# A change to a kernel

A Trainium2 kernel in raw Bass. Each change is traced through the code before it is run; then its result is given, and at the end why.

## The inputs

From the reference program:

~~~python
D_MODEL = 1024
BATCH = 1
SEQ = 512
DEPTH = 1
CHUNK = 64
Q_BLOCK = 128
NORM_EPS = 1e-6
MASK_VALUE = -1e30
TINY = 1e-30
MIX_WIDTH = D_MODEL
HGRN_HEADS = 4
HGRN_WIDTH = MIX_WIDTH // 4
HGRN_KEY_DIM = HGRN_WIDTH // HGRN_HEADS
HGRN_VAL_DIM = HGRN_WIDTH // HGRN_HEADS
POOL_WINDOWS = (2, 4, 8, 16)
POOL_GROUPS = len(POOL_WINDOWS)
POOL_WIDTH = MIX_WIDTH // 4
POOL_GROUP_DIM = POOL_WIDTH // POOL_GROUPS
FOX_HEADS = 8
FOX_WIDTH = MIX_WIDTH // 2
FOX_HEAD_DIM = FOX_WIDTH // FOX_HEADS
IN_WIDTHS = (HGRN_WIDTH, HGRN_WIDTH, HGRN_WIDTH, HGRN_WIDTH,
             POOL_WIDTH, POOL_WIDTH,
             FOX_WIDTH, FOX_WIDTH, FOX_WIDTH, FOX_WIDTH, FOX_HEADS)
IN_WIDTH = int(sum(IN_WIDTHS))
IN_SPLIT_POINTS = tuple(int(v) for v in np.cumsum(IN_WIDTHS)[:-1])
RWKV_HEAD = 64
RWKV_HEADS = D_MODEL // RWKV_HEAD
RWKV_DIM = RWKV_HEADS * RWKV_HEAD
DECAY_LORA = 64
ICLR_LORA = 64
GATE_LORA = 160
GN_EPS = 64e-5
RWKV_COLS = sum(RWKV_SPLIT)
NSA_HEAD = 64
CONV_W = 3
def setup_inputs(seed=0):
    out = dict(first_inputs(seed))
    for name, value in second_inputs(seed + 1).items():
        if name != "x":
            out[name + "_2"] = value
    return out
def setup_inputs(seed=0):
    import zlib
    import numpy as np
    out = dict(_drawn_inputs(seed))
    spreads = {}
    factors = {'rwkv_a0_2': 2.791, 'rwkv_ln_b_2': 4.801, 'cmp_pos_k_2': 8.0, 'ffn_conv_b_2': 4.124}
    for name, (base, spread) in spreads.items():
        noise = np.random.default_rng([zlib.crc32(name.encode()), seed]).standard_normal(out[name].shape)
        drawn = base * np.exp(spread * noise) if base else spread * noise
        out[name] = __import__('jax').numpy.asarray(drawn.astype(out[name].dtype))
    for name, factor in factors.items():
        out[name] = (out[name] * factor).astype(out[name].dtype)
    return out
~~~

## The kernel

This version passes the check below. Parts that the changes do not touch are left out, as marked.

~~~python
import concourse.bass as bass
from concourse import mybir
from contextlib import ExitStack
FP32 = mybir.dt.float32
FP32R = mybir.dt.float32r
ALU = mybir.AluOpType
ACT = mybir.ActivationFunctionType
AX = mybir.AxisListType
P = 128
T = 512
TT = T // P
D = 1024
KT = D // P
DH = 64
EPS = 1e-6
TINY = 1e-30
BIG_NEG, BIG_POS, FAR = -1e30, 1e30, 1e32
BANKS, FEW_BANKS = 8, 6
FOX_HEADS = 8
RWKV_COLS = 3360
# ... lines 21 to 31 left out
    at = 0
# ... lines 33 to 56 left out
def build_program(nc, d, x_saved, out):
    with ExitStack() as ctx:
        sems = {}
        def sem(name):
            if name not in sems:
                sems[name] = ctx.enter_context(nc.semaphore(name))
            return sems[name]
# ... lines 64 to 67 left out
        stat = tensor("stat", 256)
# ... lines 69 to 77 left out
        def view(at, *dims, of=arena):
            n = words(dims)
            v = of[:, at:at + n]
            if len(dims) == 2:
                v = v.rearrange("p (a b) -> p a b", a=dims[0])
            elif len(dims) == 3:
                v = v.rearrange("p (a b c) -> p a b c", a=dims[0], b=dims[1])
            elif len(dims) == 4:
                v = v.rearrange("p (a b c e) -> p a b c e", a=dims[0], b=dims[1], c=dims[2])
            return v
# ... lines 88 to 99 left out
        def over(ap, n):
            return ap.unsqueeze(1).broadcast_to([P, n, ap.shape[1]])
        def along(ap, n):
            return ap.unsqueeze(2).broadcast_to([P, ap.shape[1], n])
        def across(col):
            return col.broadcast_to([P, DH])
        ident, head_ones = cst("ident"), cst("head_ones")
# ... lines 107 to 113 left out
        at = S0 + 4096
# ... lines 115 to 150 left out
        at = S0 + 4096
# ... lines 152 to 187 left out
        at = S0 + 4096
        q_n = view(at, KT, T)
# ... lines 190 to 193 left out
        v_s, v_w = view(at + 4096, TT, 256), view(at + 5120, TT, 256)
        at += 6144
        xk, xv = view(at, 4, T), view(at + 2048, 4, T)
        nsa_prob = view(at, 8, T)
        at += 4096
        gates, gl_w = view(at, TT, 3, 16), named("gate_w", at + 192, KT, 48, dtype=FP32)
        gl_hi, gl_lo = named("gate_w_hi", at + 576, KT, 48), named("gate_w_lo", at + 192, KT, 48)
        at += 960
        w1k, w1v = view(at, 16, P), view(at + 2048, 16, P)
        nsa_pt = view(at, 8, T)
        at += 4096
        w2k, w2v, pos_k, pos_v = view(at, DH), view(at + 64, DH), view(at + 128, 16), view(at + 144, 16)
        at += 160
        hb, hx, h2, hid_k, hid_v = (view(at, 2), view(at + 2, 124), view(at + 126, 124),
# ... lines 208 to 219 stand in the diff
        at += 2048
        assert at <= ARENA, at
        nsa_o = view(0, KT, T)
        nsa_two = c_sc[:, 0, 0:256].rearrange("p (b t) -> p b t", b=2)
        oa_hi, oa_lo = named("oa_hi", 0, KT, T), named("oa_lo", S0, KT, T)
        at = S0 + 12288
        sig_a, sig_b = view(at, 4, T), view(at + 2048, 4, T)
        m_t = named("m_t", at + 4096, KT, T, dtype=FP32)
        m_lo, m_hi = named("m_lo", at + 4096, KT, T), named("m_hi", at + 8192, KT, T)
# ... lines 229 to 234 left out
        at = S0 + 2 * FF_TILES * T
# ... lines 236 to 240 left out
        base = {}
        total = [0]
        def jobs(name, n):
            base[name] = total[0]
            total[0] += n
        def attention_jobs(name, quads, tables=False):
            order = {}
# ... lines 248 to 298 left out
        J = {}
        def job(*key):
            J[key] = total[0]
            total[0] += 1
# ... lines 303 to 306 left out
        for q in range(4):
# ... lines 308 to 339 left out
            for g in range(2):
                job(q, "mu", g, 1)
                job(q, "g", g)
            for g in range(2):
                job(q, "my", g, 1)
            for c in range(TT):
                job(q, "w", c)
            for g in range(2):
                for z in range(2):
                    job(q, "e", g, z)
            twice(q, "s")
            if q < 3:
# ... lines 352 to 362 stand in the diff
        jobs("n3", KT)
        jobs("ff", 44)
        jobs("y3", 8)
# ... lines 366 to 374 left out
        def ps(j):
            return bank[bank_use(j)[0]][:, :]
        def wait_full(eng, j):
            b, n = bank_use(j)
            eng.wait_ge(full[b], n + 1)
        def wait_read(eng, j):
            b, n = bank_use(j)
            eng.wait_ge(free[b], n + 1)
        def claim(pe, j):
            b, n = bank_use(j)
            if n:
                pe.wait_ge(free[b], n)
            elif b >= FEW_BANKS:
                pe.wait_ge(sem("hg_taken"), b - FEW_BANKS + 1)
# ... lines 389 to 391 left out
        pieces = []
        released = []
        piece_of = {}
# ... lines 395 to 408 left out
        def channels(job, *loads, apart=1):
            width = sum(src.shape[2] for _, src in loads)
            cuts = [(slice(0, KT), slice(a, min(a + P, width))) for a in range(0, width, P)]
            add_use(loads, KT, width, cuts, [("job", job + apart * n) for n in range(len(cuts))])
        def tokens(job, w, a, width, rows=D):
# ... lines 414 to 431 left out
        w1, w2 = d["w_in"], d["w_in_2"]
# ... lines 433 to 447 left out
        for q in range(4):
            for m, kind in ((1, "k"), (0, "r"), (2, "v")):
                channels(ra(q, kind), (0, cols(w2, 1024 * m + 256 * q, 1024 * m + 256 * q + 256)),
                         apart=ra(q, kind, 1) - ra(q, kind))
        nb = RWKV_COLS
        for n in range(2):
            channels(base["kcvc"] + 2 * n, (0, cols(w2, nb + 1024 + 256 * n, nb + 1280 + 256 * n)))
        for n in range(4):
            loads = []
            for x in range(2):
# ... lines 458 to 464 stand in the diff
        tokens(base["vw"], w2, nb + 2304, 256)
        zg = RWKV_COLS + NSA_COLS
        for hf in range(2):
            for m, (w, a) in enumerate(((w2, zg), (w2, zg + D), (d["w_branch_rwkv_2"], 0), (d["w_branch_nsa_2"], 0))):
                for n in range(2):
                    c0 = a + 512 * hf + 256 * n
                    channels(base["merge"] + 16 * hf + 4 * m + 2 * n, (0, cols(w, c0, c0 + 256)))
# ... lines 472 to 480 left out
        for n, loads in enumerate(uses):
# ... lines 482 to 491 left out
        def counter():
            count = [0]
            def join(eng):
                count[0] += 1
                eng.drain().then_inc(phase_done, 1)
                eng.wait_ge(phase_done, 4 * count[0])
# ... lines 498 to 500 left out
        def phase_loads(act, name, pairs):
            for dst, src in pairs:
                act.dma_start(dst, src).then_inc(sem("loaded_" + name), 16)
# ... lines 504 to 506 left out
        def have(eng, name, times=1):
            eng.wait_ge(sem("loaded_" + name), load_total[name] * times)
# ... lines 509 to 520 left out
        L_NSA = plan_loads("nsa", [(gl_w, cols(w2, RWKV_COLS + 2560, RWKV_COLS + 2608)),
# ... lines 522 to 538 left out
        def fox_quad(k):
            i, units = k % TT, []
            for tile in (2 * (k // TT), 2 * (k // TT) + 1):
                for x in range(2):
                    half, h = slice(x * DH, x * DH + DH), 2 * tile + x
# ... lines 544 to 546 left out
        def nsa_quad(k):
            p, i, units = k // TT, k % TT, []
            for keys, v in ((k_s, v_s), (k_w, v_w)):
                for x in range(2):
                    half, g = slice(x * DH, x * DH + DH), 2 * (p // 4) + x
# ... lines 552 to 568 left out
        def _(sp):
            for i in (0, 2, 1, 3):
                sp.dma_start(x_tok[:, i, :], d["x"][i * P:(i + 1) * P, :]).then_inc(x_in[i], 16)
            for n, loads in enumerate(uses):
                if n >= RAW_SLOTS:
                    wait_released(sp, [p for p in range(len(pieces)) if pieces[p][0] == n - RAW_SLOTS][-1])
# ... lines 575 to 581 left out
        def _(pe):
            join = counter()
            def mm(o, w, x, first=True, last=True):
                return pe.matmul(o, w, x, start=first, stop=last)
            def fill(j, ins):
                ins.then_inc(full[bank_use(j)[0]], 1)
            def transposes(j, tiles, width=P):
                claim(pe, j)
                for i, t in enumerate(tiles):
                    ins = pe.transpose(ps(j)[:, i * P:(i + 1) * P], t, ident)
                fill(j, ins)
            def mm3(o, w, x, first, last):
                mm(o, w[0], x[0], first, False)
                mm(o, w[0], x[1], False, False)
                return mm(o, w[1], x[0], False, last)
# ... lines 597 to 602 left out
            def to_channels(j, x):
                w = take_piece()
                claim(pe, j)
                for k in range(KT):
                    ins = mm3(ps(j)[0:w[0].shape[2], :], [v[:, k, :] for v in w], [v[:, k, :] for v in x],
                              k == 0, k == KT - 1)
                fill(j, ins)
            def to_tokens(j0, x, width, ready=None):
                k0, kt = 0, x[0].shape[1]
                while k0 < kt:
                    w = take_piece()
                    k1 = k0 + w[0].shape[1]
                    if ready:
                        pe.wait_ge(sem(ready), k1)
                    for i in range(TT):
                        if k0 == 0:
                            claim(pe, j0 + i)
                        for k in range(k0, k1):
                            ins = mm3(ps(j0 + i)[:, 0:width], [v[:, k, i * P:(i + 1) * P] for v in x],
                                      [v[:, k - k0, :] for v in w], k == 0, k == kt - 1)
                        if k1 == kt:
                            fill(j0 + i, ins)
                    if k1 < kt:
                        ins.then_inc(w_read, 1)
                    k0 = k1
# ... lines 628 to 632 left out
            def attend(name, between=()):
                order = base[name]
# ... lines 635 to 645 left out
                        ins = mm(ps(j)[:, at_:at_ + w], q, keys, True, name == "nsa")
# ... lines 647 to 659 left out
                for s in range(quads + 3):
# ... lines 661 to 669 left out
                    if s >= 3:
                        k = s - 3
                        j = order["V", k]
                        for b in range(2):
                            for n in turn_jobs(k, b):
                                wait_read(pe, order["T", k, n])
# ... lines 676 to 693 left out
            h_both = (h_hi, h_lo)
# ... lines 695 to 697 left out
            def level_products(i):
# ... lines 699 to 704 left out
                for pair in range(2):
# ... lines 706 to 708 left out
                    for m in range(4):
                        c, n = 2 * pair + m // 2, m % 2
                        for x in range(2):
                            half = slice(x * DH, x * DH + DH)
# ... lines 713 to 793 left out
            both = (slice(0, DH), slice(DH, P))
# ... lines 795 to 811 left out
            def rwkv_out(q):
                pe.wait_ge(sem("rwkv_o_ready"), q + 1)
                for n in range(2):
                    transposes(J[q, "out", n], [y_q[:, c, n * P:(n + 1) * P] for c in range(TT)])
# ... lines 816 to 819 left out
            for q in range(4):
# ... lines 821 to 996 left out
                for m in range(1, 8):
# ... lines 998 to 1004 left out
                    if m < 7:
# ... lines 1006 to 1010 left out
                        else:
                            fill(st, ins)
                    if m == 1:
                        pe.wait_ge(sem("y_started"), q + 1)
                    for n in range(2):
                        for x in range(2):
                            ins = mm(o[c, n, x][both[z]], a_r[both[x], n, c, 1, both[z]], state[both[x], n, :], False,
                                     m >= 6 and n == 1)
                            if m == 7 and n == 1:
                                fill(J[q, "y", x], ins)
                    if q < 3 and m < 7:
# ... lines 1022 to 1044 stand in the diff
                for t in range(16):
                    mm(ps(j)[:, 0:124], w1[:, t, :], x[:, :, 2 * t:2 * t + 16 * CMP_N - 15:16], t == 0, t == 15)
# ... lines 1047 to 1101 stand in the diff
                    if hf == 0 and m >= 2:
                        pe.wait_ge(sem("oa_lo" if m == 2 else "ob_lo"), KT)
                    for c in range(4):
                        to_channels(base["merge"] + 16 * hf + 4 * m + c, x)
            project_out("y2", (m_hi, m_lo), "m_lo")
            join(pe)
            norm(2, norm_3)
            join(pe)
            for n in range(4 * 11):
                to_channels(base["ff"] + n, h_both)
# ... lines 1112 to 1114 left out
        def _(act):
            join = counter()
# ... lines 1117 to 1122 left out
            def run(o, i, f, **kw):
                return act.activation(o, i, f, **kw)
            def read(j, ins):
                ins.then_inc(free[bank_use(j)[0]], 1)
            def copy_out(j, o, scale=1.0, width=512, parts=slice(0, P)):
# ... lines 1128 to 1135 stand in the diff
                    act.wait_ge(w_loaded[n % RAW_SLOTS], loaded_at[n])
                    if p >= 2:
                        wait_released(act, p - 2)
                    run(hi, raw, ACT.Copy).then_inc(w_hi, 1)
            def hi_of(name, o, i):
                run(o, i, ACT.Copy).then_inc(sem(name + "_hi"), 1)
            def norm_hi(n, gain):
                for k in range(KT):
                    j = base["n%d" % (n + 1)] + k
                    wait_full(act, j)
                    run(h_hi[:, k, :], ps(j), ACT.Copy, scale=params(gain, k)).then_inc(sem("h_hi"), 1)
# ... lines 1147 to 1160 left out
            def attend(name, between=()):
                order = base[name]
                done, quads, _, probs, pt = ATT[name]
                def exponential(k, n):
                    wait_read(act, order["S", k, n])
# ... lines 1166 to 1174 left out
                for s in range(quads + 2):
                    for h in table_heads(s) if name == "fox" else ():
                        copy_out(order["B", h], fc_tab[:, h, :])
                    if s >= 4:
                        wait_full(act, order["V", s - 4])
# ... lines 1180 to 1201 left out
            for name in P1:
# ... lines 1203 to 1205 left out
                if name in SILU:
# ... lines 1207 to 1210 left out
                    run(sig[:, s % 2, :], ps(j), ACT.Sigmoid).then_inc(sem("silu_sig"), 1)
# ... lines 1212 to 1233 left out
                if name == "q1":
# ... lines 1235 to 1239 left out
                    run(fc_e[0:8, :], fc_e[0:8, :], ACT.Ln, bias=1.0).then_inc(sem("fox_log"), 1)
                    run(hg_log, hg_log, ACT.Ln, bias=1.0).then_inc(sem("hg_logs"), 1)
# ... lines 1242 to 1252 left out
            for c in range(2):
                act.wait_ge(sem("hg_summed"), c + 1)
                run(hg_o[:, c, :], bank[6 + c][:, :], ACT.Copy).then_inc(sem("hg_taken"), 1)
# ... lines 1256 to 1265 left out
            def nothing():
                pass
# ... lines 1268 to 1304 left out
            run(lo_g2, lo_g2, ACT.Sigmoid).then_inc(sem("lora_ready"), 1)
# ... lines 1306 to 1310 left out
            def rwkv_out(q):
                for n in range(2):
                    copy_out(J[q, "out", n], oa_t[:, 2 * q + n, :])
# ... lines 1314 to 1324 left out
            for q in range(4):
# ... lines 1326 to 1331 left out
                run(t1_q[:, 0, :], k_q[:, 0, :], ACT.Square, scale=params("k_k", 2 * q)).then_inc(sem("kk_squares"), 1)
# ... lines 1333 to 1335 left out
                run(t1_q[:, 1, :], k_q[:, 1, :], ACT.Square, scale=params("k_k", 2 * q + 1)).then_inc(sem("kk_squares"), 1)
# ... lines 1337 to 1340 left out
                run(pm_q, b_q, ACT.Exp, bias=stat[:, 32:33], scale=LOG_DECAY).then_inc(sem("decays_ready"), 1)
# ... lines 1342 to 1353 left out
                if q:
                    act.wait_ge(sem("gates_ready"), q)
# ... lines 1356 to 1376 left out
                phase_loads(act, "ln", L_LN[q])
                for g in range(2):
                    to_pair(J[q, "mu", g, 1], g, mid)
                    copy_out(J[q, "g", g], g_q[:, 2 * g:2 * g + 2, :].rearrange("p c x -> p (c x)"))
                for c in range(3):
                    copy_out(J[q, "w", c], w_a[:, c].rearrange("p h x -> p (h x)"))
                y_out(q)
                if q < 3:
                    mix_of(q + 1, "k", 0)
                    stream_to(J[q + 1, "k", 1])
# ... lines 1387 to 1396 stand in the diff
                    stream_to(j)
                    wait_full(act, j)
                    run(dst[0:64, 2 * n, :], ps(j)[0:64, :], ACT.Copy)
# ... lines 1400 to 1412 stand in the diff
            def keys_out(name, k):
                for m in range(2):
                    j = base[name] + m
                    stream_to(j)
                    copy_out(j, k[:, m, :])
            def block_exp(i):
                act.wait_ge(sem("cmp_shifted"), i + 1)
# ... lines 1420 to 1460 stand in the diff
            for hf in range(2):
                b0 = base["merge"] + 16 * hf
                if hf:
                    act.wait_ge(sem("merged"), 4)
                for m, dst in enumerate((sig_a, sig_b)):
                    for c in range(4):
# ... lines 1467 to 1469 left out
                        read(j, run(dst[:, c, :], ps(j), ACT.Sigmoid))
                        for k in (2 * c, 2 * c + 1) if hf == 0 else ():
                            if m == 0:
                                hi_of("ob", ob_hi[:, k, :], nsa_o[:, k, :])
                            else:
                                act.wait_ge(sem("ob_lo"), KT)
# ... lines 1476 to 1491 left out
            for n in range(11):
# ... lines 1493 to 1500 left out
                for m in range(2):
# ... lines 1502 to 1504 left out
                    run(ff_s[:, m, :], ff_c[:, m, :], ACT.Sigmoid).then_inc(sem("ff_sig"), 1)
# ... lines 1506 to 1515 left out
        def _(pool):
            join = counter()
# ... lines 1518 to 1558 left out
            def scale_output(q):
                pool.wait_ge(sem("gates_ready"), q + 1)
# ... lines 1561 to 1563 left out
            for q in range(4):
# ... lines 1565 to 1570 left out
                for g in range(2):
                    pool.tensor_tensor(part(pw_even, g), part(low, g), over(m_blk, 8), ALU.mult).then_inc(
# ... lines 1573 to 1580 left out
                for m in range(2):
                    for g in range(2):
                        pool.tensor_tensor(part(e_m[m], g), part(low, g), over(m_e[:, m, :], 8), ALU.mult).then_inc(
                            sem("between_ready"), 1)
                have(pool, "ln", q + 1)
# ... lines 1586 to 1589 left out
                v16, t16 = (x.rearrange("p c (h v) -> p (c h) v", v=DH) for x in (v_tok, t3_q))
                after(pool.tensor_tensor(t16, v16, along(bonus, DH), ALU.mult))
                after(pool.tensor_tensor(t3_q, t3_q, over(ln_q[:, 1, :], TT), ALU.add))
# ... lines 1593 to 1600 stand in the diff
            join(pool)
            pool.memset(ff_pad[:, :, 0:2], 0.0).then_inc(sem("ff_pads"), 1)
            have(pool, "y3")
            gains("y3", 2, y_tok3, gain3)
            join(pool)
        @block.vector
        def _(dve):
            join = counter()
# ... lines 1609 to 1616 left out
            def then(ins):
                after(mark(ins))
            def read(j, ins):
                ins.then_inc(free[bank_use(j)[0]], 1)
            def tt(o, a, b, op):
                return dve.tensor_tensor(o, a, b, op)
            def stt(o, a, s, b, op0, op1):
                return dve.scalar_tensor_tensor(o, a, s, b, op0, op1)
            def ts(o, a, s1, s2=None, op0=ALU.mult, op1=None):
                if op1 is None:
# ... lines 1627 to 1634 stand in the diff
                    tt(raw_r, raw, hi.bitcast(FP32), ALU.subtract).then_inc(w_lo, 1)
            def lo_of(name, n, o, i, hi):
                dve.wait_ge(sem(name + "_hi"), n + 1)
                return tt(o, i, hi.bitcast(FP32), ALU.subtract)
            def lo_tile(name, n, o, i, hi):
                lo_of(name, n, o[:, n, :], i[:, n, :], hi[:, n, :]).then_inc(sem(name + "_lo"), 1)
# ... lines 1641 to 1647 left out
            def norm(n, xn, gain):
# ... lines 1649 to 1663 left out
                for k in range(KT):
                    j = base["n%d" % (n + 1)] + k
                    wait_full(dve, j)
                    dve.wait_ge(sem("h_hi"), KT * n + k + 1)
# ... lines 1668 to 1685 left out
            def attend(name, bias, factor, finish, between=()):
                order = base[name]
                done, quads, _, probs, _ = ATT[name]
                def minimum(s, n):
# ... lines 1690 to 1693 left out
                    if s >= 3:
                        wait_full(dve, order["T", s - 3, turn_job(s - 3, n)])
# ... lines 1696 to 1700 left out
                for s in range(quads + 4):
# ... lines 1702 to 1704 left out
                    if s >= 4:
                        wait_full(dve, order["V", s - 4])
# ... lines 1707 to 1751 left out
            def state_take(c):
                j = base["hs", c]
                wait_full(dve, j)
                both = over(head_ones, 2)
# ... lines 1756 to 1864 left out
            def nothing():
                pass
# ... lines 1867 to 1889 left out
            ms, scale = stat[:, 56:72], stat[:, 72:88]
# ... lines 1891 to 1894 left out
            def norm_scale(q):
                dve.wait_ge(sem("gn_root"), q + 1)
                then(dve.reciprocal(scale, ms))
                tt(by_16(y_q), by_16(y_q), along(scale, DH), ALU.mult).then_inc(sem("y_scaled"), 1)
# ... lines 1899 to 1906 left out
            for q in range(4):
# ... lines 1908 to 1947 left out
                by_tile = lambda t, n: t[:, n, :].rearrange("p (c t) -> p c t", c=TT)
# ... lines 1949 to 1987 left out
                tt(by_16(v_mid), by_16(v_tok), along(stat[:, 36:52], DH), ALU.add).then_inc(sem("v_centred"), 1)
# ... lines 1989 to 2023 left out
                for m in range(1, 7):
# ... lines 2025 to 2030 left out
                                  s_part[:, m % 2, n, m // 2, :], ALU.mult, ALU.add)
                    if m < 6:
                        ins.then_inc(sem("state_ready"), 1)
# ... lines 2034 to 2053 stand in the diff
                wait_read(dve, j)
# ... lines 2055 to 2094 stand in the diff
                then(tt(s3, s3, over(c_01[:, i, :], 16), ALU.mult))
# ... lines 2096 to 2104 stand in the diff
                then(ins)
            def nsa_bias(u):
                p, i, x = u // (4 * TT), u // 4 % TT, u % 2
                if u == 0:
                    slopes(0)
                elif u % (4 * TT) == 8 and p + 1 < NSA_HEADS // 2:
                    if p:
                        for n in range(4):
                            wait_read(dve, base["nsa"]["S", TT * p - 1, n])
# ... lines 2114 to 2196 left out
def _constants():
# ... lines 2198 to 2218 left out
    rwkv[:, 0:256] = np.concatenate([(s < c) & by(16), s <= c, s < c, s <= c], 1)
    rwkv[:, 256:320] = c < s
    rwkv[:, 320:384] = by(16)
    for m, n in enumerate((32, 64)):
        rwkv[:, 384 + CHUNK * m:448 + CHUNK * m] = by(n) & ~by(n // 2)
    rwkv[:, 512:576] = s == c
    rwkv[:, 576:1088] = t % CHUNK != 0
    rwkv[:, 1088:1600] = t % P != 0
    n = np.arange(32)
    tok = (np.arange(TT)[None, :, None] * P + np.arange(P)[:, None, None]).astype(f)
# ... lines 2229 to 2236 stand in the diff
def _layouts(a):
    import numpy as np
    par = np.zeros((P, N_PCOLS), np.float32)
    def put(name, x, parts=P):
        at, n = PCOLS[name]
        par[0:parts, at:at + n] = x
    def by_tile(v):
        return v.reshape(-1, P).T
    mu = a["rwkv_mu_2"][0]
    put("pre_norm", by_tile(a["pre_norm_g"][0]))
# ... lines 2247 to 2252 left out
    at = PCOLS["mu_lora"][0]
# ... lines 2254 to 2290 left out
~~~

## The check

Each version is built for the chip and then run in the instruction-level simulator with its race detector on. The run must end, and the outputs must be finite and agree with the reference within bounds. A version can fail by a data race, a semaphore race, a deadlock, NaN or inf, wrong values, a read of memory that it has not written, or a refusal by the build. The simulator fills memory that was never written with NaN and refuses most reads of bytes that still belong to an earlier tile. The race detector takes semaphore waits and drains, with what follows from them, as order. Queue order serves between TensorE's matmuls and transposes, except in the row-tile case below; on another engine it does not order a compute instruction's write after an earlier compute instruction's read, whatever the distance. It also counts as data races, when nothing orders them, two engines on one PSUM bank and 32-partition quadrant, reads included; two matmuls from different row tiles of one tiling mode into one bank and quadrant; and two Pool instructions in which different Q7 cores both read or both write the same 16 partitions, the cores being counted from each operand's start partition. A wait on an engine's compute instruction covers its earlier compute instructions. Most reads of SBUF or PSUM bytes last written under another tensor's name are refused, padding included.

## Change 1, to the kernel above

~~~diff
--- before.py
+++ after.py
@@ -208,12 +208,11 @@
                                     view(at + 250, 4, 32), view(at + 378, 4, 32))
         hs = view(at + 506, 124)
         at += 630
-        hid4 = view(at, 4, 4, 32)
-        k_cmp = view(at + 512, 2, 32)
+        hid2, k_bd = view(at, 2, P), view(at + 256, 2, DH)
         at += 576
-        v_bd = view(at, 4, 4, DH)
+        v_bd, gates_raw = view(at, 2, P), view(at + 256, T)
         at += 1024
-        c_bias, c_01, v_mask = view(at, TT, 16 * 32), view(at + 2048, TT, 32), view(at + 2176, 4)
+        c_bias, c_01, v_mask = view(at, TT, 16 * 32), view(at + 2048, TT, 32), view(at + 2176, 2)
         at += 2180
         nsa_more = view(at - 2180, 4, T)
         c_sc, c_pt = view(at, 2, 512), view(at + 1024, 2, 512)
@@ -352,11 +351,27 @@
                 job(q + 1, "k", 0)
             twice(q, "y")
             job(q, "st")
+        jobs("kcvc", 4)
         twice(3, "out")
-        for name, n in (("kcvc", 4), ("q", 8), ("gates", 1), ("hidden", 2), ("ks", 2), ("blocks", 2),
-                        (("cs", 0), 2), ("vs", 4), (("cv", 0), 3), (("cs", 1), 2), ("kw", 2), (("cv", 1), 3),
-                        (("cs", 2), 2), ("vw", 4), (("cv", 2), 3), (("cs", 3), 2), (("cv", 3), 3)):
-            jobs(name, n)
+        for n in range(8):
+            job("q", n)
+            for key in ((), ("hidden", 0), ("hidden", 1), ("blocks", 0), ("blocks", 1), ("gates", 0), ("gates", 1), ())[n:n + 1]:
+                if key:
+                    job(*key)
+        job("cs", 0)
+        def block_jobs(i):
+            for m in range(3):
+                job("cv", i, m)
+            if i < TT - 1:
+                job("cs", i + 1)
+        jobs("ks", 2)
+        block_jobs(0)
+        jobs("vs", 4)
+        block_jobs(1)
+        jobs("kw", 2)
+        block_jobs(2)
+        jobs("vw", 4)
+        block_jobs(3)
         attention_jobs("nsa", NSA_HEADS * TT // 2)
         jobs("merge", 32)
         jobs("y2", 8)
@@ -458,7 +473,7 @@
                 for half in range(2):
                     a = nb + (2 * (n // 2) + half) * 256 + (2 * (n % 2) + x) * DH
                     loads.append((x * P + half * DH, cols(w2, a, a + DH)))
-            channels(base["q"] + 2 * n, *loads)
+            channels(J["q", 2 * n], *loads, apart=J["q", 2 * n + 1] - J["q", 2 * n])
         channels(base["ks"], (0, cols(w2, nb + 1536, nb + 1792)))
         tokens(base["vs"], w2, nb + 1792, 256)
         channels(base["kw"], (0, cols(w2, nb + 2048, nb + 2304)))
@@ -1022,23 +1037,13 @@
                         some_channels(J[q + 1, "k", 0], w_next, (m,))
                 if q < 3:
                     fill(J[q + 1, "k", 0], some_channels(J[q + 1, "k", 0], w_next, (7,)))
-            rwkv_out(3)
-            join(pe)
             for n in range(4):
                 to_channels(base["kcvc"] + n, h_both)
-            for n in range(8):
-                to_channels(base["q"] + n, h_both)
-            have(pe, "nsa")
-            pe.wait_ge(sem("gate_lo"), 1)
-            j = base["gates"]
-            claim(pe, j)
-            for i in range(TT):
-                for k in range(KT):
-                    ins = mm3(ps(j)[:, 48 * i:48 * i + 48], [v[:, k, i * P:(i + 1) * P] for v in h_both],
-                              (gl_hi[:, k, :], gl_lo[:, k, :]), k == 0, k == KT - 1)
-            fill(j, ins)
-            for m, (w1, x, pos) in enumerate(((w1k, xk, pos_k), (w1v, xv, pos_v))):
-                j = base["hidden"] + m
+            rwkv_out(3)
+            def hidden(m):
+                w1, x, pos = ((w1k, xk, pos_k), (w1v, xv, pos_v))[m]
+                j = J["hidden", m]
+                have(pe, "nsa")
                 for n in range(2):
                     wait_read(pe, base["kcvc"] + 2 * m + n)
                 claim(pe, j)
@@ -1047,55 +1052,82 @@
                 for t in range(16):
                     ins = mm(ps(j)[:, 128:130], w1[:, t, :], pos[:, t:t + 1].broadcast_to([P, 2]), t == 0, t == 15)
                 fill(j, ins)
+            def block_keys():
+                j = J["blocks", 0]
+                pe.wait_ge(sem("hidden_ready"), 1)
+                claim(pe, j)
+                fill(j, mm(ps(j)[0:64, 0:128], w2k, hid_k.rearrange("p g n -> p (g n)")))
+            def block_tokens():
+                j = J["blocks", 1]
+                pe.wait_ge(sem("hidden_ready"), 2)
+                claim(pe, j)
+                for y in range(2):
+                    ins = mm(ps(j)[:, y * DH:(y + 1) * DH], hid2[:, y, :], w2v)
+                fill(j, ins)
+            def gate_channels():
+                j = J["gates", 0]
+                pe.wait_ge(sem("gate_lo"), 1)
+                claim(pe, j)
+                for k in range(KT):
+                    ins = mm3(ps(j)[0:48, :], (gl_hi[:, k, :], gl_lo[:, k, :]), [v[:, k, :] for v in h_both],
+                              k == 0, k == KT - 1)
+                fill(j, ins)
+            def gate_tokens():
+                j = J["gates", 1]
+                wait_read(pe, J["gates", 0])
+                claim(pe, j)
+                for i in range(TT):
+                    ins = mm(ps(j)[:, 48 * i:48 * i + 48], gates_raw[0:48, i * P:(i + 1) * P], ident[0:48, 0:48])
+                fill(j, ins)
+            def nothing():
+                pass
+            after_q = (nothing, lambda: hidden(0), lambda: hidden(1), block_keys, block_tokens, gate_channels, gate_tokens,
+                       nothing)
+            for n in range(8):
+                to_channels(J["q", n], h_both)
+                after_q[n]()
+            for n in range(8):
+                wait_read(pe, J["q", n])
+            wait_read(pe, J["blocks", 0])
+            wait_read(pe, J["blocks", 1])
+            def block_scores(i):
+                j = J["cs", i]
+                claim(pe, j)
+                for p in range(8):
+                    ins = mm(ps(j)[:, p * DH:(p + 1) * DH], q_n[:, p, i * P:(i + 1) * P], k_bd[:, p // 4, :])
+                fill(j, ins)
+            def block_values(i):
+                pe.wait_ge(sem("cmp_probs"), i + 1)
+                transposes(J["cv", i, 0], [c_sc[:, i % 2, x * P:(x + 1) * P] for x in range(4)])
+                wait_read(pe, J["cv", i, 0])
+                for m in range(2):
+                    claim(pe, J["cv", i, 1 + m])
+                for b in range(4):
+                    for m, half in enumerate(both):
+                        ins = mm(ps(J["cv", i, 1 + m])[:, b * P:(b + 1) * P], v_bd[half, b // 2, :],
+                                 c_pt[half, i % 2, b * P:(b + 1) * P])
+                        if b == 3:
+                            fill(J["cv", i, 1 + m], ins)
+            block_scores(0)
             for n in range(2):
                 to_channels(base["ks"] + n, h_both)
-            j = base["blocks"]
-            pe.wait_ge(sem("hidden_ready"), 1)
-            claim(pe, j)
-            fill(j, mm(ps(j)[0:64, 0:128], w2k, hid_k.rearrange("p g n -> p (g n)")))
-            pe.wait_ge(sem("hidden_ready"), 2)
-            claim(pe, j + 1)
-            for g in range(4):
-                ins = mm(ps(j + 1)[:, g * DH:(g + 1) * DH], hid4[:, g].rearrange("p h n -> p (h n)"), w2v)
-            fill(j + 1, ins)
-            for n in range(8):
-                wait_read(pe, base["q"] + n)
-            wait_read(pe, base["blocks"])
-            wait_read(pe, base["blocks"] + 1)
-            def block_scores(i):
-                for x in range(2):
-                    j = base["cs", i] + x
-                    claim(pe, j)
-                    for n in range(8):
-                        half = slice(x * DH, x * DH + DH)
-                        ins = mm(ps(j)[:, n * 32:(n + 1) * 32], q_n[half, n, i * P:(i + 1) * P], k_cmp[half, n // 4, :])
-                    fill(j, ins)
-            def block_values(i):
-                j = base["cv", i]
-                pe.wait_ge(sem("cmp_probs"), i + 1)
-                transposes(j, [c_sc[:, i % 2, x * P:(x + 1) * P] for x in range(4)])
-                wait_read(pe, j)
-                for y in range(2):
-                    claim(pe, j + 1 + y)
-                    for n in range(4):
-                        for x in range(2):
-                            g = 2 * y + x
-                            ins = mm(ps(j + 1 + y)[x * DH:x * DH + DH, n * P:(n + 1) * P], v_bd[:, g, n, :],
-                                     c_pt[:, i % 2, g * P:(g + 1) * P])
-                    fill(j + 1 + y, ins)
-            block_scores(0)
-            to_tokens(base["vs"], h_both, 256)
             block_values(0)
             block_scores(1)
+            to_tokens(base["vs"], h_both, 256)
+            block_values(1)
+            block_scores(2)
             for n in range(2):
                 to_channels(base["kw"] + n, h_both)
-            block_values(1)
-            block_scores(2)
-            to_tokens(base["vw"], h_both, 256)
             block_values(2)
             block_scores(3)
+            to_tokens(base["vw"], h_both, 256)
             block_values(3)
-            join(pe)
+            for name in ("ks", "kw"):
+                for n in range(2):
+                    wait_read(pe, base[name] + n)
+            for name in ("vs", "vw"):
+                for i in range(TT):
+                    wait_read(pe, base[name] + i)
             attend("nsa")
             for hf in range(2):
                 for m, x in enumerate((h_both, h_both, (oa_hi, oa_lo), (ob_hi, ob_lo))):
@@ -1128,8 +1160,8 @@
                 wait_full(act, j)
                 read(j, run(o, ps(j)[parts, 0:width], ACT.Copy, scale=scale))
             next_piece = [0]
-            def stream_to(j):
-                while next_piece[0] < min(piece_of[j] + 2, len(pieces)):
+            def stream_to(j, ahead=1):
+                while next_piece[0] < min(piece_of[j] + 1 + ahead, len(pieces)):
                     p = next_piece[0]
                     next_piece[0] += 1
                     n, raw, _, hi = pieces[p]
@@ -1387,10 +1419,9 @@
                 for x in range(2):
                     wait_read(act, J[q, "y", x])
                 run(sq_q, y_q, ACT.Square).then_inc(sem("gn_squared"), 1)
+            act.wait_ge(sem("gates_ready"), 4)
+            phase_loads(act, "nsa", L_NSA)
             root("gn", 3, stat[:, 56:72], stat[:, 56:72])
-            rwkv_out(3)
-            join(act)
-            phase_loads(act, "nsa", L_NSA)
             for m, dst in enumerate((xk, xv)):
                 for n in range(2):
                     j = base["kcvc"] + 2 * m + n
@@ -1400,13 +1431,31 @@
                     run(dst[64:128, 2 * n, 0:511], ps(j)[0:64, 1:512], ACT.Copy)
                     run(dst[0:64, 2 * n + 1, :], ps(j)[64:128, :], ACT.Copy)
                     read(j, run(dst[64:128, 2 * n + 1, 0:511], ps(j)[64:128, 1:512], ACT.Copy))
+            rwkv_out(3)
+            def gelu(m):
+                act.wait_ge(sem("gelu_arg"), m + 1)
+                run(hs, h2, ACT.Sigmoid, scale=1.5957691216057308).then_inc(sem("gelu_sig"), 1)
             for n in range(8):
-                stream_to(base["q"] + n)
-                if n == 6:
+                if n in (2, 3):
+                    gelu(n - 2)
+                stream_to(J["q", n])
+                if n == 3:
                     have(act, "nsa")
                     hi_of("gate", gl_hi, gl_w)
-                copy_out(base["q"] + n, q_n[:, n, :], scale=-DH ** -0.5)
-            j = base["gates"]
+                copy_out(J["q", n], q_n[:, n, :], scale=-DH ** -0.5)
+                if n == 3:
+                    j = J["blocks", 0]
+                    wait_full(act, j)
+                    act.wait_ge(sem("keys_zero"), 1)
+                    for g in range(4):
+                        x = g % 2
+                        ins = run(k_bd[x * DH:x * DH + DH, g // 2, x * 32:x * 32 + 32], ps(j)[0:64, g * 32:(g + 1) * 32],
+                                  ACT.Copy, scale=-1.0)
+                    read(j, ins)
+                if n == 5:
+                    wait_full(act, J["gates", 0])
+                    read(J["gates", 0], run(gates_raw[0:48, :], ps(J["gates", 0])[0:48, :], ACT.Copy))
+            j = J["gates", 1]
             wait_full(act, j)
             read(j, run(gates.rearrange("p i b h -> p i b h"), ps(j)[:, 0:192].rearrange("p (i h b) -> p i b h", i=TT, h=16),
                         ACT.Sigmoid))
@@ -1420,41 +1469,32 @@
                 run(c_sc[:, i % 2, :], c_sc[:, i % 2, :], ACT.Exp).then_inc(sem("cmp_exp"), 1)
             def block_out(i):
                 if i >= 2:
-                    wait_full(act, base["cv", i - 2] + 2)
-                copy_out(base["cv", i], c_pt[:, i % 2, :])
-                for y in range(2):
-                    j = base["cv", i] + 1 + y
+                    wait_full(act, J["cv", i - 2, 2])
+                copy_out(J["cv", i, 0], c_pt[:, i % 2, :])
+                for m in range(2):
+                    j = J["cv", i, 1 + m]
                     wait_full(act, j)
-                    read(j, run(nsa_o[:, 4 * y:4 * y + 4, i * P:(i + 1) * P],
-                                ps(j).rearrange("p (n t) -> p n t", n=4), ACT.Copy))
+                    read(j, run(nsa_o[:, m:8:2, i * P:(i + 1) * P], ps(j).rearrange("p (n t) -> p n t", n=4), ACT.Copy))
+            def values_out(name, v):
+                stream_to(base[name])
+                for i in range(TT):
+                    copy_out(base[name] + i, v[:, i, :], width=256)
             stream_to(base["ks"])
-            for m in range(2):
-                act.wait_ge(sem("gelu_arg"), m + 1)
-                run(hs, h2, ACT.Sigmoid, scale=1.5957691216057308).then_inc(sem("gelu_sig"), 1)
+            block_exp(0)
             keys_out("ks", k_s)
-            j = base["blocks"]
-            wait_full(act, j)
-            for g in range(4):
-                ins = run(k_cmp[(g % 2) * DH:(g % 2) * DH + DH, g // 2, :], ps(j)[0:64, g * 32:(g + 1) * 32], ACT.Copy,
-                          scale=-1.0)
-            read(j, ins)
-            stream_to(base["vs"])
-            block_exp(0)
-            for i in range(TT):
-                copy_out(base["vs"] + i, v_s[:, i, :], width=256)
             block_out(0)
-            stream_to(base["kw"])
+            stream_to(base["vs"], 0)
             block_exp(1)
+            values_out("vs", v_s)
+            block_out(1)
+            stream_to(base["kw"] + 1, 0)
+            block_exp(2)
             keys_out("kw", k_w)
-            block_out(1)
-            stream_to(base["vw"])
-            block_exp(2)
-            for i in range(TT):
-                copy_out(base["vw"] + i, v_w[:, i, :], width=256)
             block_out(2)
+            stream_to(base["vw"], 0)
             block_exp(3)
+            values_out("vw", v_w)
             block_out(3)
-            join(act)
             attend("nsa")
             act.wait_ge(sem("nsa_o_ready"), 1)
             phase_loads(act, "gain2", L_G2)
@@ -1593,8 +1633,6 @@
                 after(pool.tensor_tensor(t3_q, t3_q, g_q, ALU.mult))
                 pool.tensor_tensor(g_q, g_q, over(ln_q[:, 0, :], TT), ALU.mult).then_inc(sem("gates_ready"), 1)
             scale_output(3)
-            join(pool)
-            join(pool)
             have(pool, "gain2")
             gains("y2", 1, y_tok2, gain2)
             join(pool)
@@ -1627,8 +1665,8 @@
                     return dve.tensor_scalar(o, a, s1, None, op0)
                 return dve.tensor_scalar(o, a, s1, s2, op0, op1)
             next_piece = [0]
-            def stream_to(j):
-                while next_piece[0] < min(piece_of[j] + 2, len(pieces)):
+            def stream_to(j, ahead=1):
+                while next_piece[0] < min(piece_of[j] + 1 + ahead, len(pieces)):
                     _, raw, raw_r, hi = pieces[next_piece[0]]
                     next_piece[0] += 1
                     dve.wait_ge(w_hi, next_piece[0])
@@ -2034,20 +2072,15 @@
                     else:
                         read(st, ins)
             norm_sums(3)
-            norm_scale(3)
-            join(dve)
             for n in range(4):
                 stream_to(base["kcvc"] + n)
-            for n in range(8):
-                stream_to(base["q"] + n)
-                if n == 6:
-                    have(dve, "nsa")
-                    lo_of("gate", 0, gl_lo, gl_w, gl_hi).then_inc(sem("gate_lo"), 1)
-            stream_to(base["ks"])
+                if n == 0:
+                    norm_scale(3)
             for hid in (hid_k, hid_v):
                 dve.memset(hid[:, :, 31:32], 0.0)
-            for n, hid in enumerate((hid_k, hid_v)):
-                j = base["hidden"] + n
+            dve.memset(k_bd, 0.0).then_inc(sem("keys_zero"), 1)
+            def gelu(m):
+                hid, j = (hid_k, hid_v)[m], J["hidden", m]
                 wait_full(dve, j)
                 then(dve.tensor_copy(hb, ps(j)[:, 128:130]))
                 read(j, ts(hx, ps(j)[:, 0:124], hb[:, 0:1], None, ALU.add))
@@ -2055,40 +2088,46 @@
                 then(tt(h2, hx, hx, ALU.mult))
                 then(ts(h2, h2, 0.044715, 1.0, ALU.mult, ALU.add))
                 tt(h2, h2, hx, ALU.mult).then_inc(sem("gelu_arg"), 1)
-                dve.wait_ge(sem("gelu_sig"), n + 1)
+            def gelu_end(m):
+                hid = (hid_k, hid_v)[m]
+                dve.wait_ge(sem("gelu_sig"), m + 1)
                 ins = tt(hid[:, :, 0:31], hx.rearrange("p (g n) -> p g n", g=4), hs.rearrange("p (g n) -> p g n", g=4),
                          ALU.mult)
-                if n == 0:
+                if m == 0:
                     ins.then_inc(sem("hidden_ready"), 1)
                     dve.wait_ge(sem("hidden_ready"), 1)
                 else:
                     then(ins)
-                    for g in range(4):
-                        ins = dve.tensor_copy(hid4[:, g], over(hid[:, g, :], 4))
+                    for y in range(2):
+                        ins = dve.tensor_copy(hid2[:, y].rearrange("p (a c) -> p a c", a=2),
+                                              over(hid[:, 2 * y:2 * y + 2, :].rearrange("p x n -> p (x n)"), 2))
                     ins.then_inc(sem("hidden_ready"), 1)
-            stream_to(base["ks"] + 1)
-            j = base["blocks"] + 1
-            wait_full(dve, j)
-            for g in range(4):
-                ins = tt(v_bd[:, g], over(ps(j)[:, g * DH:(g + 1) * DH], 4), along(v_mask, DH), ALU.mult)
-            read(j, ins)
-            wait_read(dve, base["gates"])
-            for i in range(TT):
-                for j in ([base["vs"]], [base["kw"]], [base["kw"] + 1, base["vw"]], [])[i]:
-                    stream_to(j)
-                j = base["cs", i]
+            for n in range(8):
+                stream_to(J["q", n])
+                if n in (1, 2):
+                    gelu(n - 1)
+                    gelu_end(n - 1)
+                if n == 3:
+                    have(dve, "nsa")
+                    lo_of("gate", 0, gl_lo, gl_w, gl_hi).then_inc(sem("gate_lo"), 1)
+                if n == 5:
+                    j = J["blocks", 1]
+                    wait_full(dve, j)
+                    for y in range(2):
+                        ins = tt(v_bd[:, y].rearrange("p (x v) -> p x v", x=2), over(ps(j)[:, y * DH:(y + 1) * DH], 2),
+                                 along(v_mask, DH), ALU.mult)
+                    read(j, ins)
+            stream_to(base["ks"])
+            wait_read(dve, J["gates", 1])
+            def block_softmax(i):
+                j = J["cs", i]
                 sc = c_sc[:, i % 2, :]
                 s3 = sc.rearrange("p (h n) -> p h n", n=32)
-                s4 = sc.rearrange("p (g x n) -> p g x n", x=2, n=P)
-                bias4 = c_bias[:, i, :].rearrange("p (g x n) -> p g x n", x=2, n=P)
                 if i >= 2:
-                    wait_full(dve, base["cv", i - 2])
-                for x in range(2):
-                    wait_full(dve, j + x)
-                    read(j + x, tt(s4[:, :, x, :], ps(j + x)[:, 0:256].rearrange("p (g n) -> p g n", g=2),
-                                   bias4[:, :, x, :], ALU.add))
-                for x in range(2):
-                    wait_read(dve, j + x)
+                    wait_full(dve, J["cv", i - 2, 0])
+                wait_full(dve, j)
+                read(j, tt(sc, ps(j), c_bias[:, i, :], ALU.add))
+                wait_read(dve, j)
                 then(dve.reduce_max(stat[:, 104:120], s3, axis=AX.X))
                 tt(s3, s3, along(stat[:, 104:120], 32), ALU.subtract).then_inc(sem("cmp_shifted"), 1)
                 dve.wait_ge(sem("cmp_exp"), i + 1)
@@ -2096,9 +2135,17 @@
                 then(dve.reduce_sum(stat[:, 120:136], s3, axis=AX.X))
                 then(ts(stat[:, 120:136], stat[:, 120:136], TINY, None, ALU.max))
                 then(dve.reciprocal(stat[:, 136:152], stat[:, 120:136]))
-                then(tt(stat[:, 136:152], stat[:, 136:152], gates[:, i, 0, :], ALU.mult))
+                by_tile = stat[:, 136:152].rearrange("p (y g x) -> p y g x", y=2, g=4)
+                then(tt(by_tile, by_tile, gates[:, i, 0, :].rearrange("p (y x g) -> p y g x", y=2, x=2), ALU.mult))
                 tt(s3, s3, along(stat[:, 136:152], 32), ALU.mult).then_inc(sem("cmp_probs"), 1)
-            join(dve)
+            block_softmax(0)
+            stream_to(base["vs"], 0)
+            block_softmax(1)
+            stream_to(base["kw"] + 1, 0)
+            block_softmax(2)
+            stream_to(base["vw"], 0)
+            block_softmax(3)
+            stream_to(base["vw"])
             def slopes(p):
                 for x in range(2):
                     ins = ts(tab[:, p % 2, x, :], dist, -2.0 ** (-8.0 * (nsa_head(p, x) + 1) / NSA_HEADS))
@@ -2229,8 +2276,9 @@
     seen = (16 * n + 31 <= tok) & (n < CMP_N)
     slopes = 2.0 ** (-8.0 * np.arange(1, 17) / 16)
     bias = -slopes.astype(f)[None, None, :, None] * (tok - (16 * n + 15.5).astype(f))[:, :, None, :]
-    bias = np.where(seen[:, :, None, :], bias, BIG_NEG).astype(f)
-    v_mask = (p // 32 == np.arange(4)[None, :]).astype(f)
+    order = [8 * (h // 8) + 4 * (h % 2) + h // 2 % 4 for h in range(16)]
+    bias = np.where(seen[:, :, None, :], bias, BIG_NEG).astype(f)[:, :, order, :]
+    v_mask = (p // 32 % 2 == np.arange(2)[None, :]).astype(f)
     return {"c_stay": stay, "c_levels": levels, "c_inv_count": inv_count, "c_sel8": sel8,
             "c_rwkv": rwkv, "c_cmp_bias": bias.reshape(P, TT, 512), "c_cmp_01": seen.astype(f),
             "c_v_mask": v_mask}
~~~

### Trace

1. Hunks in order.
 - Layout: `hid2, k_bd`, two-slab `v_bd`, `gates_raw`, two-column `v_mask`.
 - Jobs: kcvc before the last "out"; q interleaved with hidden, blocks and gates; one "cs" job per tile instead of two.
 - q pieces: `apart` now comes from J.
 - PE: both joins go; new `hidden`, `block_keys`, `block_tokens`, `gate_channels`, `gate_tokens`; new scores and values; read waits before attend.
 - ACT: `ahead` argument; NSA loads move behind gates_ready 4; kcvc before `rwkv_out(3)`; gelu inside the q loop; new `k_bd` and `gates_raw` writes; new `block_out`.
 - Pool: two joins go.
 - DVE: two joins go; `k_bd` memset, gelu split, `block_softmax`.
 - Constants: bias reordered, mask by `p // 32 % 2`.

2. Space. `hid2` takes 2*128 = 256 words, `k_bd` 2*64 = 128, so 384 of 576. `v_bd` takes 256 and `gates_raw` 512, so 768 of 1024. `v_mask` ends at 2178 of 2180. The total does not grow.

3. Does the barrier count stay level? `join` waits for `phase_done >= 4*count`. PE, ACT, Pool and DVE each lose exactly two joins, so the later joins still pair.

4. Do the job order and PE issue order agree? The slice gives q0, q1, hidden0, q2, hidden1, q3, blocks0, q4, blocks1, q5, gates0, q6, gates1, q7. `after_q` issues the same. Then cs0, ks, cv0 (three), cs1, vs, cv1, cs2, kw, cv2, cs3, vw, cv3 matches the PE calls. For q pieces, q0 and q1 are 1 apart, q2 and q3 are 2 apart; `apart` computes that. Bank counts advance in issue order.

5. Head order. q tile p carries in half x the head 8*(p//4)+4x+p%4, from the load offsets. Scores use `k_bd[:, p // 4, :]`, whose rows 64x.. and columns 32x.. hold group 2*(p//4)+x. Score column block h = 2p+x therefore belongs to head `8*(h//8)+4*(h%2)+h//2%4`, which is exactly `order`. For h=3 (p=1, x=1) this is 5, as required; for h=15 it is 15. The gate rearrangement `(y x g) -> p y g x` picks the same head. `k_bd` off-diagonals come from the memset; ACT waits for `keys_zero` before writing.

6. Values. Column block b of `c_sc` holds tiles 2b and 2b+1, so `c_pt` partitions are (m, x, n). `hid2` columns are (a, x, n), making the product's partitions the same. The mask keeps x = p//32%2 in `v_bd`. With half m, output partitions are (x, v) of tile 2b+m, and `nsa_o[:, m:8:2, ...]` stores tiles m, m+2, m+4, m+6. For b=3, m=1 that is tile 7, with group pair b//2 = 1. Correct.

7. Could the row tiles collide? The halves are 64-row operands, so m=0 and m=1 are different row tiles. Their outputs are jobs 1+m, adjacent jobs claimed separately, hence separate banks on the rotation implied; `bank_use` itself is left out. Each matmul starts its own disjoint columns and nothing accumulates across them.

8. Gates. `gate_channels` gives 48 partitions by 512; ACT copies them into `gates_raw[0:48]`; PE waits `wait_read(pe, J["gates", 0])` and multiplies by a 48-square identity. Output layout `48*i + 3h+b` agrees with ACT's `(i h b)`. The logits pass once through this multiply, before a sigmoid. The operand dtype definitions are left out, though `transposes` already pairs arena views with `ident`.

9. Does the q loop deadlock? ACT n=1 converts q2. PE finishes q1 and hidden0; DVE n=1 has streamed q2 and runs gelu(0), raising gelu_arg to 1. ACT n=2 answers with gelu_sig 1, then streams q3 against q1's release. DVE ends gelu0, hidden_ready 1, and does the same for m=1 at n=2, with ACT answering at n=3. ACT issues the gate hi before copying q3; DVE waits for it at n=3. Blocks0 follows q3, blocks1 follows q4, gates0 follows q5; each consumer comes at or after its producer. No cycle appears.

10. Does the tail deadlock with `ahead=0`? If tokens pieces are A and B and `piece_of` names A: ACT converts ks1, then vsA inside `keys_out`. DVE does softmax0, vsA, softmax1. PE does values0 and scores1 before vs, so softmax1 can finish, ACT having run block_exp(1) before `values_out`. DVE's `stream_to(base["kw"] + 1, 0)` then supplies vsB, kw0, kw1; ACT converts vsB in `values_out`, and kw0, kw1 after block_out(1), whose probs 2 are already out. Softmax2, vwA, softmax3 and the closing `stream_to(base["vw"])` behave alike. If `piece_of` names B, B is merely streamed sooner. Both close.

11. Write after read on DVE. `stat[:, 136:152]` is read by the last multiply of softmax i and rewritten in i+1. Queue order is not enough here, but `wait_full(dve, j)` for cs i+1 follows PE's `cmp_probs` wait. `c_sc` slot 0 at i=2 waits cv0's transposes; `c_pt` waits cv 0,2, the last value matmul. `hx` and `hb` are held by the gelu_sig and hidden_ready waits.

12. Which waits replace the join before attend? PE waits reads of q, ks, kw, vs and vw, covering `q_n`, `k_s`, `v_s` and the others. DVE's `nsa_two` overlays `c_sc[:, 0]`, last read by cv2's transposes; softmax3's wait on cs3 covers them. `nsa_more` overlays `c_bias`, whose last read DVE awaits. Where `tab` lies is left out.

13. The join after RWKV is the weakest place. ACT issues NSA loads after gates_ready 4, while DVE may still run `norm_sums(3)` and Pool `scale_output(3)`; ACT also writes `xk`, and DVE clears `hid` and `k_bd`. A race exists if `y_q`, `sq_q`, `g_q`, `t3_q` lie under those destinations. The views are in left-out lines, so no overlap can be shown. `q_n`, by contrast, is written only after ACT's `rwkv_out(3)`, which follows rwkv_o_ready 4 through PE. The wait on `gates_ready` covers Pool's earlier reads.

14. Does the new RWKV tail block itself? ACT roots before kcvc; DVE's norm_scale needs gn_root 4 and only kcvc0 and kcvc1 hi, both obtainable before PE's out. No cycle.

15. Weighing: indices, waits and banks close as far as is printed. The riskiest new access is the early NSA loads and `xk` writes over RWKV storage, held by `act.wait_ge(sem("gates_ready"), 4)` as far as is printed; a race there is the only ranked alternative. The forecast is a pass.

Verdict before the run: it passes the check (chance of passing: 69 in 100).

### Result

The version passed the check. It also gave the right result on a Trainium2 chip.

## Why change 1 passed

A near version deadlocked:

~~~text
DeadlockException: Deadlock detected!
simulate(): machine quiescent with 19 timeline(s) still parked — deadlock:
  core 0 I-13225: parked on SemWait { wait: SyncWait { sync_type: semaphore, id: 206, ant_name: Some("cmp_shifted"), wait_mode: sem_ge_imm, wait_value: Some(1), wait_reg: None }, receive_overhead_ns: 8 }
  core 0 I-14676: parked on SemWait { wait: SyncWait { sync_type: semaphore, id: 209, ant_name: Some("loaded_gain2"), wait_mode: sem_ge_imm, wait_value: Some(16), wait_reg: None }, receive_overhead_ns: 8 }
[cut]
~~~

From that version to this one:

~~~diff
--- before.py
+++ after.py
@@ -2139,5 +2139,4 @@
                 then(tt(by_tile, by_tile, gates[:, i, 0, :].rearrange("p (y x g) -> p y g x", y=2, x=2), ALU.mult))
                 tt(s3, s3, along(stat[:, 136:152], 32), ALU.mult).then_inc(sem("cmp_probs"), 1)
-            stream_to(base["ks"] + 1)
             block_softmax(0)
             stream_to(base["vs"], 0)
~~~

The place most likely to break is the interleaving of weight pieces with the block softmax on ACT and DVE, where each engine waits for the other.

In the passing version, DVE's `stream_to(base["ks"])` takes at most one piece past ks0, so it ends at ks1. ACT's own `stream_to(base["ks"])` has converted ks1 before `block_exp(0)`. DVE therefore reaches `block_softmax(0)` and raises `cmp_shifted` to 1. It takes the first vs piece only afterwards, in `stream_to(base["vs"], 0)`. ACT converts that piece in `keys_out`, after `block_exp(0)`.

The near version had `stream_to(base["ks"] + 1)` before `block_softmax(0)`. With the default `ahead=1` that reaches one piece past ks1, the first vs piece, and DVE waits there in `dve.wait_ge(w_hi, next_piece[0])`. ACT does not convert it before `block_exp(0)`, which waits for the softmax.

The message shows the wait for `cmp_shifted` at 1. DVE's `w_hi` wait is the likely partner, as the listing is cut. The `loaded_gain2` wait is likely Pool's, downstream: ACT issues that load only after the attention.

The rule comes from the code: the look-ahead of an engine that waits for the other's conversion may not reach a piece that the other engine converts only after a result still owed to it.

The trace in hindsight. The forecast was right. Step 10 decided it: it puts DVE's softmax0 before vsA and ACT's vsA inside `keys_out`, after `block_exp(0)`, which is the order that the near version broke. Step 15 names another access, the early NSA loads, as the riskiest. Step 13 rests on left-out views, step 7 on the left-out `bank_use`, step 8 on left-out dtype definitions, step 12 on the left-out place of `tab`, and step 10 on the left-out cutting of token pieces. The simulator pass settles the overlap doubt of step 13 for that check, and the deadlock doubts of steps 9, 10 and 14. The chip run shows a right result there; it does not prove that every order is safe.

To carry over. When two engines stream the same weight pieces with a look-ahead between phases that depend on each other, and one waits for the other's conversion of each piece, list the last piece each call of the waiting engine reaches, look-ahead included, and check that the other engine converts it before its next wait on a result the waiting engine still owes.
